# A change to a kernel

A Trainium2 kernel in Tile. Each change is traced through the code before it is run; then its result is given, and at the end why.

## The inputs

From the reference program:

~~~python
D_MODEL = 2048
BATCH = 1
SEQ = 256
DEPTH = 2
N_MIXERS = 3
N_HGRN_LAYERS = (DEPTH + N_MIXERS - 1) // N_MIXERS
DEEPNORM_ALPHA = (2 * DEPTH) ** 0.25
DEEPNORM_BETA = (8 * DEPTH) ** -0.25
LN_EPS = 1e-5
RMS_EPS = 1e-6
ROPE_THETA = 500000.0
ROPE_FRACTION = 4
HG_HEAD_DIM = 128
HG_HEADS = D_MODEL // HG_HEAD_DIM
HG_CHUNK = 64
NSA_HEAD_DIM = 128
NSA_HEADS = D_MODEL // NSA_HEAD_DIM
NSA_KV_GROUPS = 4
CMP_BLOCK = 32
CMP_STRIDE = 16
CMP_HIDDEN = 256
SLC_BLOCK = 64
SLC_TOPK = 16
NSA_WINDOW = 512
NSA_Q_BLOCK = 64
FORCE_BONUS = 1.0e4
SWA_HEAD_DIM = 64
SWA_HEADS = D_MODEL // SWA_HEAD_DIM
SWA_KV_HEADS = 4
SWA_WINDOW = 128
HG_IN = 4 * D_MODEL
NSA_IN = NSA_HEADS * NSA_HEAD_DIM + 6 * NSA_KV_GROUPS * NSA_HEAD_DIM + 3 * NSA_HEADS + D_MODEL
SWA_IN = SWA_HEADS * SWA_HEAD_DIM + 2 * SWA_KV_HEADS * SWA_HEAD_DIM + D_MODEL
kernel_name = "hybrid_hgrn2_nsa_swa_sink_deepnorm"
F32 = jnp.float32
_drawn_inputs = setup_inputs
def setup_inputs(seed: int = 0) -> dict:
    key = jax.random.key(seed)
    ks = iter(jax.random.split(key, 48))
    D = D_MODEL
    def dense(fan_in, fan_out, scale=1.0):
        return jax.random.normal(next(ks), (fan_in, fan_out), F32) * (fan_in ** -0.5) * scale
    def gain(n):
        return 1.0 + 0.02 * jax.random.normal(next(ks), (n,), F32)
    def small(shape):
        return 0.02 * jax.random.normal(next(ks), shape, F32)
    x = jax.random.normal(next(ks), (BATCH, SEQ, D), F32)
    positions = (jax.random.randint(next(ks), (BATCH, 1), 0, 4096, dtype=jnp.int32)
                 + jnp.arange(SEQ, dtype=jnp.int32)[None, :])
    hgrn_lb_logits = 0.5 * jax.random.normal(next(ks), (N_HGRN_LAYERS, D), F32)
    cmp_in = CMP_BLOCK * NSA_HEAD_DIM
    return {
        "x": x,
        "positions": positions,
        "hgrn_lb_logits": hgrn_lb_logits,
        "l0_w_in": dense(D, HG_IN),
        "l0_g_norm": gain(D),
        "l0_w_out": dense(D, D, DEEPNORM_BETA),
        "l0_ln_g": gain(D),
        "l0_ln_b": small((D,)),
        "l1_w_in": dense(D, NSA_IN),
        "l1_cmp_pos_k": small((CMP_BLOCK, NSA_HEAD_DIM)),
        "l1_cmp_w1_k": dense(cmp_in, CMP_HIDDEN),
        "l1_cmp_w2_k": dense(CMP_HIDDEN, NSA_HEAD_DIM),
        "l1_cmp_pos_v": small((CMP_BLOCK, NSA_HEAD_DIM)),
        "l1_cmp_w1_v": dense(cmp_in, CMP_HIDDEN),
        "l1_cmp_w2_v": dense(CMP_HIDDEN, NSA_HEAD_DIM),
        "l1_w_out": dense(D, D, DEEPNORM_BETA),
        "l1_ln_g": gain(D),
        "l1_ln_b": small((D,)),
        "l2_w_in": dense(D, SWA_IN),
        "l2_sinks": 0.5 * jax.random.normal(next(ks), (SWA_HEADS,), F32),
        "l2_w_out": dense(D, D, DEEPNORM_BETA),
        "l2_ln_g": gain(D),
        "l2_ln_b": small((D,)),
        "l3_w_in": dense(D, HG_IN),
        "l3_g_norm": gain(D),
        "l3_w_out": dense(D, D, DEEPNORM_BETA),
        "l3_ln_g": gain(D),
        "l3_ln_b": small((D,)),
    }
def setup_inputs(seed=0):
    import zlib
    import numpy as np
    out = dict(_drawn_inputs(seed))
    spreads = {}
    factors = {'l0_g_norm': 8.0,
     'l0_ln_g': 2.789,
     'l0_ln_b': 2.793,
     'l1_cmp_pos_k': 8.0,
     'l1_cmp_w1_k': 5.047,
     'l1_cmp_w2_k': 4.818,
     'l1_cmp_pos_v': 35.147,
     'l1_ln_g': 8.414,
     'l1_ln_b': 8.214}
    for name, (base, spread) in spreads.items():
        noise = np.random.default_rng([zlib.crc32(name.encode()), seed]).standard_normal(out[name].shape)
        drawn = base * np.exp(spread * noise) if base else spread * noise
        out[name] = __import__('jax').numpy.asarray(drawn.astype(out[name].dtype))
    for name, factor in factors.items():
        out[name] = (out[name] * factor).astype(out[name].dtype)
    return out
~~~

## The kernel

This version passes the check below.

~~~python
import math
from contextlib import ExitStack
import concourse.bass as bass
import concourse.tile as tile
from concourse import mybir
from concourse._compat import with_exitstack
F32 = mybir.dt.float32
F32R = mybir.dt.float32r
I32 = mybir.dt.int32
AF = mybir.ActivationFunctionType
OP = mybir.AluOpType
AX = mybir.AxisListType
PSUM = bass.MemoryType.PSUM
DRAM = bass.MemoryType.DRAM
D = 2048
S = 256
NT = S // 128
KT = D // 128
KG = KT // 4
DEPTH = 2
ALPHA = (2 * DEPTH) ** 0.25
LN_EPS = 1e-5
RMS_EPS = 1e-6
SCALE = 128.0 ** -0.5
NEG = -1.0e30
NB = S // 16 - 1
ORDER = list(range(7)) + list(range(14, 6, -1))
AHEAD = 300
WARM = 8
PT = 2
INV_FREQ = [1.0, 0.44036659598350525, 0.1939227432012558, 0.08539710193872452,
            0.03760603070259094, 0.016560440883040428, 0.007292664609849453,
            0.0032114461064338684, 0.0014142135623842478, 0.0006227724370546639,
            0.00027424818836152554, 0.00012076973507646471, 5.3182957344688475e-05,
            2.34199997066753e-05, 1.0313385246263351e-05, 4.541670477919979e-06]
TP1 = 6.28125
TP2 = 254.0 / 2 ** 17
TP3 = 2 * math.pi - TP1 - TP2
ROUND = 12582912.0
BLOCKS = list(range(16)) + list(range(31, 15, -1))
C_Q, C_KC, C_VC, C_KS, C_VS, C_KW, C_VW, C_G, C_Z = (
    0, 2048, 2560, 3072, 3584, 4096, 4608, 5120, 5168)
@with_exitstack
def trunk(ctx, tc, a, out):
    nc = tc.nc
    pe, act, dve, pool = nc.tensor, nc.scalar, nc.vector, nc.gpsimd
    x = a["x"].rearrange("o s d -> (o s) d")
    xt = a["xT"].rearrange("(k p) s -> p k s", p=128)
    y = out.rearrange("o s d -> (o s) d")
    consts = ctx.enter_context(tc.tile_pool(name="consts", bufs=1))
    acts = ctx.enter_context(tc.tile_pool(name="acts", bufs=4))
    wts = ctx.enter_context(tc.tile_pool(name="wts", bufs=5, side="right"))
    pj = ctx.enter_context(tc.tile_pool(name="pj", bufs=4, space=PSUM))
    mx = ctx.enter_context(tc.tile_pool(name="mx", bufs=4, space=PSUM))
    dram = ctx.enter_context(tc.tile_pool(name="dram", bufs=1, space=DRAM))
    norm0 = dram.tile([S, D], F32, name="norm0")
    def pjb(shape):
        return pj.tile(shape, F32, name="pjb", tag="pjb")
    def mxb(shape):
        return mx.tile(shape, F32, name="mxb", tag="mxb")
    def split(hi, lo, src):
        act.activation(hi, src, AF.Copy)
        dve.tensor_tensor(lo, src, hi.bitcast(F32), op=OP.subtract)
    ident = consts.tile([128, 128], F32, name="ident")
    pool.memset(ident, 1.0)
    pool.affine_select(ident, ident, pattern=[[-1, 128]], compare_op=OP.is_equal, fill=0.0,
                       base=0, channel_multiplier=1)
    class Pair:
        def __init__(self, name):
            self.hi = [acts.tile([128, 4, S], F32R, name=name + "h") for _ in range(KG)]
            self.lo = [acts.tile([128, 4, S], F32R, name=name + "l") for _ in range(KG)]
        def put(self, g, t, src):
            c = slice(128 * t, 128 * (t + 1))
            split(self.hi[g][:, :, c], self.lo[g][:, :, c], src)
        def at(self, k, c):
            return self.hi[k // 4][:, k % 4, c], self.lo[k // 4][:, k % 4, c]
    def load(w, j, c0, n):
        raw = slot([128, 2, n], F32, "wr", 3, 1)
        nc.sync.dma_start(raw, w[256 * j:256 * (j + 1), c0:c0 + n].rearrange("(k p) n -> p k n", p=128))
        return raw
    def weights(w, j, c0, n):
        return parts(load(w, j, c0, n))
    wide = ExitStack()
    extra = [None]
    turn = {}
    def widen():
        extra[0] = wide.enter_context(tc.tile_pool(name="wide", bufs=3, side="right"))
    def narrow():
        wide.close()
        extra[0] = None
    widen()
    def slot(shape, dtype, name, n, more):
        turn[name] = i = (turn.get(name, -1) + 1) % (n + more)
        p, b = (extra[0], more) if extra[0] and i >= n else (wts, n)
        return p.tile(shape, dtype, name=name, tag=name, bufs=b)
    def parts(raw):
        hi = slot(list(raw.shape), F32R, "wh", 5, 3)
        lo = slot(list(raw.shape), F32R, "wl", 5, 3)
        with tc.high_priority(AHEAD):
            split(hi, lo, raw)
        return hi, lo
    def tok_step(ps, xs, k, t, wh, wl):
        xh, xl = xs.at(k, slice(128 * t, 128 * (t + 1)))
        pe.matmul(ps, xh, wh, start=(k == 0), stop=False)
        pe.matmul(ps, xh, wl, start=False, stop=False)
        pe.matmul(ps, xl, wh, start=False, stop=(k == KT - 1))
    def project(xs, w, c0, also=None, n=512):
        ps = [pjb([128, n]) for _ in range(NT)]
        for j in range(KT // 2):
            hi, lo = weights(w, j, c0, n)
            for kk in range(2):
                for t in range(NT):
                    tok_step(ps[t], xs, 2 * j + kk, t, hi[:, kk], lo[:, kk])
            if also:
                also(j)
        return ps
    def project_by_tile(xs, w, c0, after):
        ps = [pjb([128, 512]) for _ in range(NT)]
        ws = [weights(w, j, c0, 512) for j in range(KT // 2)]
        for t in range(NT):
            for k in range(KT):
                hi, lo = ws[k // 2]
                tok_step(ps[t], xs, k, t, hi[:, k % 2], lo[:, k % 2])
            after(t, ps[t])
    def project_t(xs, w, c0, before=None):
        ps = [pjb([128, 2, S]) for _ in range(2)]
        for j in range(KT // 2):
            hi, lo = before(j) if before else weights(w, j, c0, 512)
            for kk in range(2):
                k = 2 * j + kk
                xh, xl = xs.at(k, slice(0, S))
                for b in range(4):
                    o = ps[b // 2][:, b % 2]
                    c = slice(128 * b, 128 * (b + 1))
                    pe.matmul(o, hi[:, kk, c], xh, start=(k == 0 and b % 2 == 0), stop=False,
                              skip_group_check=True)
                    pe.matmul(o, hi[:, kk, c], xl, start=False, stop=False, skip_group_check=True)
                    pe.matmul(o, lo[:, kk, c], xh, start=False, stop=(k == KT - 1),
                              skip_group_check=True)
        return ps
    def transposed(src):
        ps = mxb([128, 4, 128])
        for i in range(4):
            pe.transpose(ps[:, i], src[:, i], ident)
        return ps
    halves = consts.tile([128, 16], F32, name="halves")
    same = consts.tile([128, 128], I32, name="same")
    lvl = consts.tile([128, 4, NT, 64], I32, name="lvl")
    tri = consts.tile([128, NT, 128], F32, name="tri")
    cmask = consts.tile([128, NT, 16], F32, name="cmask")
    lb = consts.tile([128, KT], F32, name="lb")
    oml = consts.tile([128, KT], F32, name="oml")
    cc = consts.tile([128, NT, 32], F32, name="cc")
    ss = consts.tile([128, NT, 32], F32, name="ss")
    g0c = consts.tile([128, KT], F32, name="g0c")
    b0c = consts.tile([128, KT], F32, name="b0c")
    def rsqrt(o, v):
        pool.tensor_tensor(o, v, halves[:, :v.shape[1]], op=OP.pow)
    def columns(p, src):
        r = p.tile([KT, 128], F32, name="rows")
        nc.gpsimd.dma_start(r, src)
        ps = mxb([128, KT])
        pe.transpose(ps, r, ident[:KT, :KT])
        return ps
    def masks(p):
        pool.memset(halves, -0.5)
        vf = p.tile([128, 128], F32, name="vf")
        pool.memset(vf, 1.0)
        v = vf.rearrange("p (b j) -> p b j", j=8)
        pool.affine_select(v, v, pattern=[[-8, 16], [0, 8]], compare_op=OP.is_ge, fill=0.0,
                           base=0, channel_multiplier=1)
        pool.affine_select(v, v, pattern=[[8, 16], [1, 8]], compare_op=OP.is_ge, fill=0.0,
                           base=0, channel_multiplier=-1)
        dve.tensor_copy(same, vf)
        lvf = p.tile([128, 4, NT, 64], F32, name="lvf")
        pool.memset(lvf, 1.0)
        for i in range(4):
            m = 8 << i
            for t in range(NT):
                v = lvf[:, i, t].rearrange("p (b j) -> p b j", j=m)
                pool.affine_select(v, v, pattern=[[-2 * m, 64 // m], [0, m]], compare_op=OP.is_ge, fill=0.0,
                                   base=-m * t, channel_multiplier=1)
                pool.affine_select(v, v, pattern=[[2 * m, 64 // m], [0, m]], compare_op=OP.is_ge, fill=0.0,
                                   base=m - 1 + m * t, channel_multiplier=-1)
        dve.tensor_copy(lvl, lvf)
        lt = p.tile([128, 3, KT], F32, name="lt")
        dve.tensor_copy(lt[:, 0], columns(p, a["hgrn_lb_logits"].rearrange("l (h d) -> (l h) d", d=128)))
        dve.tensor_tensor(lt[:, 1], lt[:, 0], lt[:, 0], op=OP.subtract)
        act.activation(lt[:, 1], lt[:, 1], AF.Exp)
        dve.reciprocal(lt[:, 2], lt[:, 1])
        dve.tensor_tensor(lt[:, 2], lt[:, 1], lt[:, 2], op=OP.mult)
        dve.tensor_tensor(lb, lt[:, 2], lt[:, 2], op=OP.subtract)
        dve.tensor_scalar(oml, lb, -1.0, 1.0, op0=OP.mult, op1=OP.add)
    def tables(p):
        dve.tensor_copy(g0c, columns(p, a["l0_ln_g"].rearrange("(k d) -> k d", d=128)))
        dve.tensor_copy(b0c, columns(p, a["l0_ln_b"].rearrange("(k d) -> k d", d=128)))
        ti = p.tile([128, NT], I32, name="ti")
        pool.iota(ti, pattern=[[0, NT]], base=0, channel_multiplier=1)
        dve.tensor_scalar(ti[:, 1:2], ti[:, 1:2], 120, None, op0=OP.bitwise_xor)
        tp = p.tile([128, NT], F32, name="tp")
        dve.tensor_copy(tp, ti)
        dve.tensor_scalar(tp[:, 1:2], tp[:, 1:2], 128.0, None, op0=OP.add)
        tr = p.tile([128, NT, 128], I32, name="tr")
        pool.iota(tr[:, 0], pattern=[[1, 128]], base=0, channel_multiplier=0)
        pool.iota(tr[:, 1].rearrange("p (b j) -> p b j", j=8), pattern=[[-8, 16], [1, 8]], base=248,
                  channel_multiplier=0)
        trf = p.tile([128, NT, 128], F32, name="trf")
        dve.tensor_copy(trf, tr)
        last = p.tile([128, 16], F32, name="last")
        for i, n in enumerate(ORDER + [10 ** 6]):
            pool.memset(last[:, i:i + 1], 16.0 * n + 31.0)
        for t in range(NT):
            dve.tensor_scalar(tri[:, t], trf[:, t], tp[:, t:t + 1], NEG, op0=OP.is_gt, op1=OP.mult)
            dve.tensor_scalar(cmask[:, t], last, tp[:, t:t + 1], NEG, op0=OP.is_gt, op1=OP.mult)
        pi = p.tile([128, NT], I32, name="pi")
        nc.gpsimd.dma_start(pi, a["positions"].rearrange("o (t p) -> p (o t)", p=128))
        pf = p.tile([128, NT], F32, name="pf")
        dve.tensor_copy(pf, pi)
        fr = p.tile([128, 16], F32, name="fr")
        for i, f in enumerate(INV_FREQ):
            pool.memset(fr[:, i:i + 1], f)
        ang = p.tile([128, NT, 16], F32, name="ang")
        kr = p.tile([128, NT, 16], F32, name="kr")
        sn = p.tile([128, NT, 16], F32, name="sn")
        for t in range(NT):
            dve.tensor_scalar(ang[:, t], fr, pf[:, t:t + 1], None, op0=OP.mult)
        dve.tensor_scalar(kr, ang, 1.0 / (2 * math.pi), ROUND, op0=OP.mult, op1=OP.add)
        dve.tensor_scalar(kr, kr, ROUND, None, op0=OP.subtract)
        for c in (TP1, TP2, TP3):
            dve.scalar_tensor_tensor(ang, kr, -c, ang, op0=OP.mult, op1=OP.add)
        dve.tensor_scalar(ang, ang, 3.1415925, -3.1415925, op0=OP.min, op1=OP.max)
        act.activation(ss[:, :, 16:32], ang, AF.Sin)
        act.activation(sn, ang, AF.Sin, scale=0.5)
        dve.tensor_scalar(ss[:, :, 0:16], ss[:, :, 16:32], -1.0, None, op0=OP.mult)
        dve.tensor_tensor(sn, sn, sn, op=OP.mult)
        for c in (0, 16):
            dve.tensor_scalar(cc[:, :, c:c + 16], sn, -2.0, 1.0, op0=OP.mult, op1=OP.add)
    w0 = a["l0_w_in"]
    xT = Pair("a")
    with tc.tile_pool(name="start", bufs=4) as start:
        idle = start.tile([128, 128], F32, name="idle", bufs=1)
        dve.memset(idle, 0.0)
        ps = mxb([128, 128])
        for _ in range(WARM):
            pe.matmul(ps, idle, idle, start=True, stop=True)
        loaded = {}
        def fetch(j):
            xr = start.tile([128, 2, S], F32, name="xr")
            raw = slot([128, 2, 512], F32, "wr", 3, 1)
            for c in (slice(0, 1), slice(1, 2)) if j == 0 else (slice(0, 2),):
                nc.sync.dma_start(xr[:, c], xt[:, 2 * j:2 * j + 2][:, c])
                nc.sync.dma_start(raw[:, c], w0[256 * j:256 * (j + 1), D:D + 512].rearrange(
                    "(k p) n -> p k n", p=128)[:, c])
            loaded[j] = xr, raw
        def before(j):
            if j == 0:
                fetch(0)
                fetch(1)
            if j + 2 < KT // 2:
                fetch(j + 2)
            xr, raw = loaded.pop(j)
            hi, lo = slot([128, 2, 512], F32R, "wh", 5, 3), slot([128, 2, 512], F32R, "wl", 5, 3)
            xh, xl = (v[j // 2][:, 2 * (j % 2):2 * (j % 2) + 2] for v in (xT.hi, xT.lo))
            for c in (slice(0, 1), slice(1, 2)) if j == 0 else (slice(0, 2),):
                split(xh[:, c], xl[:, c], xr[:, c])
                split(hi[:, c], lo[:, c], raw[:, c])
            return hi, lo
        first = project_t(xT, w0, D, before=before)
    with tc.tile_pool(name="setup", bufs=1) as setup:
        masks(setup)
    oT = Pair("b")
    def recurrence(g, m0, ad, pf, pq):
        f = m0.tile([128, 4, S], F32, name="f")
        kf = m0.tile([128, 4, S], F32, name="kf")
        q0 = m0.tile([128, 4, S], F32, name="q0")
        qf = m0.tile([128, 4, S], F32, name="qf")
        for i in range(2):
            act.activation(f[:, 2 * i:2 * i + 2], pf[i], AF.Sigmoid)
            act.activation(kf[:, 2 * i:2 * i + 2], pf[i], AF.Sigmoid, scale=-1.0)
        for i in range(2):
            act.activation(q0[:, 2 * i:2 * i + 2], pq[i], AF.Copy)
        for h in range(4):
            n = 4 * g + h
            dve.tensor_scalar(f[:, h], f[:, h], oml[:, n:n + 1], lb[:, n:n + 1], op0=OP.mult, op1=OP.add)
            dve.tensor_scalar(kf[:, h], kf[:, h], oml[:, n:n + 1], None, op0=OP.mult)
        wd = m0.tile([128, 4, S], F32, name="wd")
        iw = m0.tile([128, 4, S], F32, name="iw")
        qd = m0.tile([128, 4, S], F32, name="qd")
        dve.tensor_scalar(qd, f, 2.0 ** -27, None, op0=OP.max)
        fb, wb, ib, qb = (v.rearrange("p h (b j) -> p (h b) j", j=8) for v in (qd, wd, iw, qd))
        kb, q0b = (v.rearrange("p h (b j) -> p (h b) j", j=8) for v in (kf, q0))
        pool.memset(wb[:, :, 3:4], 1.0)
        dve.tensor_copy(wb[:, :, 2:5:2], fb[:, :, 3:5])
        dve.tensor_tensor(wb[:, :, 1:6:4], wb[:, :, 2:5:2], fb[:, :, 2:6:3], op=OP.mult)
        dve.tensor_tensor(wb[:, :, 0:7:6], wb[:, :, 1:6:4], fb[:, :, 1:7:5], op=OP.mult)
        dve.tensor_tensor(wb[:, :, 7], wb[:, :, 6], fb[:, :, 7], op=OP.mult)
        dve.reciprocal(iw, wd)
        dve.tensor_tensor(qb[:, :, 0:4], q0b[:, :, 0:4], ib[:, :, 0:4], op=OP.mult)
        dve.tensor_tensor(qb[:, :, 4:8], q0b[:, :, 4:8], wb[:, :, 4:8], op=OP.mult)
        dve.tensor_tensor(wb[:, :, 0:4], kb[:, :, 0:4], wb[:, :, 0:4], op=OP.mult)
        dve.tensor_tensor(wb[:, :, 4:8], kb[:, :, 4:8], ib[:, :, 4:8], op=OP.mult)
        for t in range(NT):
            ps = mxb([128, 4, 128])
            for h in range(4):
                c = slice(128 * t, 128 * (t + 1))
                pe.matmul(ps[:, h], wd[:, h, c], qd[:, h, c], start=True, stop=True)
            dve.copy_predicated(ad[:, t], same[:, None, :].to_broadcast([128, 4, 128]), ps)
        dve.tensor_tensor(qf, q0, f, op=OP.mult)
        fm = f.rearrange("p h s -> p (h s)")
        for i in range(7):
            m = 1 << i
            n = 4 * S // (2 * m)
            fv = fm.rearrange("p (b r) -> p b r", r=2)
            if i < 3:
                qv = qf.rearrange("p h (b r j) -> p (h b) r j", r=2, j=m)
                kv = kf.rearrange("p h (b r j) -> p (h b) r j", r=2, j=m)
                dve.tensor_tensor(qv[:, :, 1], qv[:, :, 1], fv[:, :, 0, None].to_broadcast([128, n, m]),
                                  op=OP.mult)
                dve.tensor_tensor(kv[:, :, 0], kv[:, :, 0], fv[:, :, 1, None].to_broadcast([128, n, m]),
                                  op=OP.mult)
            else:
                nb = 64 // m
                qv = qf.rearrange("p h (t b r j) -> p h t b r j", t=NT, r=2, j=m)
                kv = kf.rearrange("p h (t b r j) -> p h t b r j", t=NT, r=2, j=m)
                ft = fm.rearrange("p (h t b r) -> p h t b r", h=4, t=NT, r=2)
                km = m0.tile([128, 4, nb, 2, m], F32, name="km", bufs=2)
                for t in range(NT):
                    act.activation(km[:, :, :, t], kv[:, :, t, :, t], AF.Copy)
                ps = mxb([128, 4, NT, nb, m])
                for h in range(4):
                    qh = qf[:, h]
                    later = bass.AP(tensor=qh.tensor, offset=qh.offset + m,
                                    ap=[qh.ap[0], [128 - m, NT], [2 * m, nb], [1, m]])
                    pe.matmul(ps[:, h], km[:, h].rearrange("p b r j -> p (b r j)"), later, start=True,
                              stop=True)
                for t in range(NT):
                    dve.copy_predicated(
                        ad[:, t].rearrange("p h (b r j) -> p h b r j", r=2, j=m)[:, :, :, 1 - t],
                        lvl[:, i - 3, t].rearrange("p (b j) -> p b j", j=m)[:, None].to_broadcast(
                            [128, 4, nb, m]), ps[:, :, t])
                    earlier = ft[:, :, t, :, t, None].to_broadcast([128, 4, nb, m])
                    later = ft[:, :, t, :, 1 - t, None].to_broadcast([128, 4, nb, m])
                    if i < 6 or t == 1:
                        dve.tensor_tensor(qv[:, :, t, :, 1 - t], qv[:, :, t, :, 1 - t], earlier, op=OP.mult)
                    if i < 6 or t == 0:
                        dve.tensor_tensor(kv[:, :, t, :, t], kv[:, :, t, :, t], later, op=OP.mult)
            if i < 6:
                fn = m0.tile([128, n], F32, name=f"f{i}")
                dve.tensor_tensor(fn, fv[:, :, 0], fv[:, :, 1], op=OP.mult)
                fm = fn
        ps = mxb([128, 4, 128])
        for h in range(4):
            pe.matmul(ps[:, h], kf[:, h, 0:128], qf[:, h, 128:256], start=True, stop=True)
        ao = m0.tile([128, 4, 128], F32, name="ao")
        act.activation(ao, ps, AF.Copy)
        return ao
    def gated(g, m0, ad, ao, v, gz):
        for t in range(NT):
            po = mxb([128, 4, 128])
            for h in range(4):
                c = slice(128 * h, 128 * (h + 1))
                if t:
                    pe.matmul(po[:, h], ao[:, h], v[:, 0, c], start=True, stop=False)
                pe.matmul(po[:, h], ad[:, t, h], v[:, t, c], start=not t, stop=True)
            sq = m0.tile([128, 4, 128], F32, name="sq")
            st = m0.tile([128, 3, 4], F32, name="st", bufs=2)
            act.activation(sq, po, AF.Square)
            dve.tensor_reduce(st[:, 0], sq, axis=AX.X, op=OP.add)
            dve.tensor_scalar(st[:, 1], st[:, 0], 1.0 / 128, RMS_EPS, op0=OP.mult, op1=OP.add)
            rsqrt(st[:, 2], st[:, 1])
            og = m0.tile([128, 4, 128], F32, name="og")
            for h in range(4):
                dve.scalar_tensor_tensor(og[:, h], po[:, h], st[:, 2, h:h + 1], gz[:, t, h], op0=OP.mult,
                                         op1=OP.mult)
            oT.put(g, t, transposed(og))
    with tc.tile_pool(name="m0", bufs=1) as m0:
        ad = m0.tile([128, NT, 4, 128], F32, name="ad")
        pool.memset(ad, 0.0)
        for g in range(4):
            c0 = 512 * g
            pf = project_t(xT, w0, D + c0) if g else first
            pq = project_t(xT, w0, c0)
            ao = recurrence(g, m0, ad, pf, pq)
            pv = project(xT, w0, 2 * D + c0)
            v = m0.tile([128, NT, 512], F32, name="v")
            for t in range(NT):
                act.activation(v[:, t], pv[t], AF.Copy)
            gn = m0.tile([128, 512], F32, name="gn")
            nc.gpsimd.dma_start(gn, a["l0_g_norm"][None, c0:c0 + 512].to_broadcast([128, 512]))
            pz = project(xT, w0, 3 * D + c0)
            gz = m0.tile([128, NT, 4, 128], F32, name="gz")
            for t in range(NT):
                z = gz[:, t].rearrange("p h d -> p (h d)")
                act.activation(z, pz[t], AF.Silu)
                pool.tensor_tensor(z, z, gn, op=OP.mult)
            gated(g, m0, ad, ao, v, gz)
    with tc.tile_pool(name="more", bufs=1) as more:
        tables(more)
    def moments(p, hb, stats, t):
        mv = p.tile([128, 4], F32, name="mv")
        dve.bn_aggr(mv[:, 0:2], stats[:, t])
        dve.tensor_scalar(mv[:, 2:3], mv[:, 1:2], LN_EPS, None, op0=OP.add)
        rsqrt(mv[:, 3:4], mv[:, 2:3])
        return mv
    hT = Pair("a")
    with tc.tile_pool(name="n0", bufs=2) as n0:
        hb = n0.tile([128, NT, D], F32, name="hb", bufs=1)
        stats = n0.tile([128, NT, 4, 6], F32, name="stats", bufs=1)
        for c in range(4):
            cs = slice(512 * c, 512 * (c + 1))
            xr = n0.tile([128, NT, 512], F32, name="xr")
            nc.gpsimd.dma_start(xr, x[:, cs].rearrange("(t p) d -> p t d", p=128))
            def residual(t, ps, c=c, cs=cs, xr=xr):
                dve.scalar_tensor_tensor(hb[:, t, cs], xr[:, t], ALPHA, ps, op0=OP.mult, op1=OP.add)
                dve.bn_stats(stats[:, t, c], hb[:, t, cs])
            def finish(t, ps):
                residual(t, ps)
                mv = moments(n0, hb, stats, t)
                for g in range(KG):
                    h = hb[:, t, 512 * g:512 * (g + 1)]
                    dve.tensor_scalar(h, h, mv[:, 0:1], mv[:, 3:4], op0=OP.subtract, op1=OP.mult)
                    ps = transposed(h.rearrange("p (k d) -> p k d", d=128))
                    h1 = n0.tile([128, 4, 128], F32, name="h1")
                    for k in range(4):
                        n = 4 * g + k
                        act.activation(h1[:, k], ps[:, k], AF.Identity, scale=g0c[:, n:n + 1],
                                       bias=b0c[:, n:n + 1])
                    hT.put(g, t, h1)
                nc.gpsimd.dma_start(norm0[128 * t:128 * (t + 1), :], hb[:, t])
            if c < 3:
                for t, ps in enumerate(project(oT, a["l0_w_out"], 512 * c)):
                    residual(t, ps)
            else:
                project_by_tile(oT, a["l0_w_out"], 512 * c, finish)
    w1 = a["l1_w_in"]
    oT = Pair("b")
    def split2(pair, at, src):
        split(pair[0][at], pair[1][at], src)
    def three(o, a, b, start, stop):
        pe.matmul(o, a[0], b[0], start=start, stop=False)
        pe.matmul(o, a[0], b[1], start=False, stop=False)
        pe.matmul(o, a[1], b[0], start=False, stop=stop)
    def rotary(p, t, ps):
        q = p.tile([128, 4, 128], F32, name="qr")
        act.activation(q, ps.rearrange("p (h d) -> p h d", d=128), AF.Copy)
        r = p.tile([128, 2, 4, 32], F32, name="rot", bufs=1)
        c = cc[:, t, None, :].to_broadcast([128, 4, 32])
        s = ss[:, t, None, :].to_broadcast([128, 4, 32])
        pool.tensor_tensor(r[:, 0], q[:, :, 0:32], c, op=OP.mult)
        pool.tensor_tensor(r[:, 1, :, 0:16], q[:, :, 16:32], s[:, :, 0:16], op=OP.mult)
        pool.tensor_tensor(r[:, 1, :, 16:32], q[:, :, 0:16], s[:, :, 16:32], op=OP.mult)
        pool.tensor_tensor(q[:, :, 0:32], r[:, 0], r[:, 1], op=OP.add)
        return q
    class Compression:
        def __init__(self, p, which):
            self.p, self.which = p, which
        def flatten(self, src):
            pos = self.p.tile([32, 128], F32, name="pos")
            nc.gpsimd.dma_start(pos, a["l1_cmp_pos_" + self.which])
            self.w2 = self.p.tile([128, 2, 128], F32, name="w2", bufs=2)
            nc.gpsimd.dma_start(self.w2, a["l1_cmp_w2_" + self.which].rearrange("(b p) n -> p b n", p=128))
            pp = mxb([128, 32])
            pe.transpose(pp, pos, ident[:32, :32])
            pT = self.p.tile([128, 32], F32, name="pT")
            dve.tensor_copy(pT, pp)
            self.hi = self.p.tile([128, 32, 4 * NB], F32R, name="flh", bufs=2)
            self.lo = self.p.tile([128, 32, 4 * NB], F32R, name="fll", bufs=2)
            c = src.rearrange("p g (c a j) -> p a j g c", a=2, j=8)
            for i in range(2):
                fl = self.p.tile([128, 16, 4, NB], F32, name="fl")
                for b0, n, c0 in (((0, 7, 0), (14, 1, 7), (7, 7, 9)), ((0, 7, 1), (7, 8, 8)))[i]:
                    for k in range(2):
                        o = fl[:, 8 * k:8 * k + 8, :, b0:b0 + n]
                        v = c[:, 1 - k if c0 > 7 else k, :, :, c0:c0 + n]
                        dve.tensor_tensor(o, v, pT[:, 16 * i + 8 * k:16 * i + 8 * k + 8, None, None]
                                          .to_broadcast([128, 8, 4, n]), op=OP.add)
                ls = slice(16 * i, 16 * i + 16)
                split(self.hi[:, ls], self.lo[:, ls], fl.rearrange("p l g n -> p l (g n)"))
        def step(self, i):
            if i == 0:
                self.ps = mxb([4 * NB, 256])
            raw = slot([128, 4, 256], F32, "wr", 3, 1)
            nc.sync.dma_start(raw, a["l1_cmp_w1_" + self.which][512 * i:512 * (i + 1), :].rearrange(
                "(l p) n -> p l n", p=128))
            wh, wl = parts(raw)
            for k in range(4):
                l = 4 * i + k
                pe.matmul(self.ps, self.hi[:, l], wh[:, k], start=(l == 0), stop=False)
                pe.matmul(self.ps, self.hi[:, l], wl[:, k], start=False, stop=False)
                pe.matmul(self.ps, self.lo[:, l], wh[:, k], start=False, stop=(l == 31))
        def hidden(self):
            h = self.p.tile([4 * NB, 256], F32, name="hid")
            act.activation(h, self.ps, AF.Silu)
            ps = mxb([128, 2, 4 * NB])
            for b in range(2):
                pe.transpose(ps[:, b], h[:, 128 * b:128 * (b + 1)], ident[:4 * NB, :4 * NB])
            hT = self.p.tile([128, 2, 4 * NB], F32, name="hidT")
            dve.tensor_copy(hT, ps)
            return hT
    def key_projection(c0, i, also=None):
        for t, ps in enumerate(project(hT, w1, c0, also)):
            o = 16 + 256 * t + 128 * i
            split2(keys, (slice(None), slice(None), slice(o, o + 128)), transposed(rotary(cp, t, ps)))
    def value_projection(c0, i, also=None):
        for t, ps in enumerate(project(hT, w1, c0, also)):
            split2(vals, (slice(None), t, i), ps)
    with tc.tile_pool(name="cmp", bufs=1) as cp:
        xk = cp.tile([128, 4, S], F32, name="xk")
        def key_tile(t, ps):
            act.activation(xk[:, :, 128 * t:128 * (t + 1)], transposed(rotary(cp, t, ps)), AF.Copy)
        project_by_tile(hT, w1, C_KC, key_tile)
        narrow()
        attention = ctx.enter_context(ExitStack())
        kv_pool = attention.enter_context(tc.tile_pool(name="kv", bufs=1, side="right"))
        keys = [kv_pool.tile([128, 4, 528], F32R, name=f"keys{i}") for i in range(2)]
        vals = [kv_pool.tile([128, NT, 2, 512], F32R, name=f"vals{i}") for i in range(2)]
        vcb = [kv_pool.tile([16, 512], F32R, name=f"vcb{i}") for i in range(2)]
        gates = kv_pool.tile([128, NT, 48], F32, name="gates")
        ck = Compression(cp, "k")
        ck.flatten(xk)
        xv = cp.tile([128, 4, S], F32, name="xv")
        for i, ps in enumerate(project_t(hT, w1, C_VC)):
            act.activation(xv[:, 2 * i:2 * i + 2], ps, AF.Copy)
        cv = Compression(cp, "v")
        cv.flatten(xv)
        key_projection(C_KS, 0, ck.step)
        h = ck.hidden()
        ps = mxb([128, 4, NB])
        for b in range(2):
            pe.matmul(ps, ck.w2[:, b], h[:, b].rearrange("p (g n) -> p g n", n=NB), start=(b == 0), stop=(b == 1))
        kb = cp.tile([128, 4, 16], F32, name="kb")
        pool.memset(kb, 0.0)
        act.activation(kb[:, :, 0:NB], ps, AF.Copy)
        split2(keys, (slice(None), slice(None), slice(0, 16)), kb)
        value_projection(C_VS, 0, cv.step)
        h = cv.hidden()
        ps = mxb([16, 4, 128])
        for n in range(4):
            for b in range(2):
                pe.matmul(ps[:NB, n], h[:, b, NB * n:NB * (n + 1)], cv.w2[:, b], start=(b == 0), stop=(b == 1))
        split2(vcb, slice(0, NB), ps[:NB].rearrange("p g d -> p (g d)"))
        key_projection(C_KW, 1)
        n = (512 + 48) // 2
        for t, ps in enumerate(project(hT, w1, C_VW, n=n)):
            split2(vals, (slice(None), t, 1, slice(0, n)), ps)
        for t, ps in enumerate(project(hT, w1, C_VW + n, n=n)):
            split2(vals, (slice(None), t, 1, slice(n, 512)), ps[:, 0:512 - n])
            act.activation(gates[:, t], ps[:, 512 - n:n], AF.Sigmoid)
    at = attention.enter_context(tc.tile_pool(name="at", bufs=2))
    def scores(g, t, q):
        qT = [at.tile([128, 4, 128], F32R, name=f"qT{i}") for i in range(2)]
        split2(qT, slice(None), transposed(q))
        n = t + 1
        ps = []
        for h0 in (0, 2):
            p = at.tile([128, 2, 16 + 256 * n], F32, name=f"p{t}")
            pw = p[:, :, 16:].rearrange("p h (j i s) -> p h j i s", i=2, s=128)
            ps.append((p, pw))
            for h in range(2):
                qh = [v[:, h0 + h] for v in qT]
                b = mxb([128, 16 + 256])
                three(b, qh, [v[:, g, 0:272] for v in keys], True, True)
                dve.tensor_tensor(p[:, h, 0:16], b[:, 0:16], cmask[:, t], op=OP.add)
                if t:
                    act.activation(p[:, h, 16:272], b[:, 16:272], AF.Copy)
                    b = mxb([128, 16 + 256])
                    three(b[:, 16:272], qh, [v[:, g, 272:528] for v in keys], True, True)
                dve.tensor_tensor(pw[:, h, t], b[:, 16:272].rearrange("p (i s) -> p i s", i=2),
                                  tri[:, t, None, :].to_broadcast([128, 2, 128]), op=OP.add)
            st = at.tile([128, 3, 3, 2], F32, name="st")
            top, total, fac = st[:, 0], st[:, 1], st[:, 2]
            dve.tensor_reduce(top[:, 0], p[:, :, 0:16], axis=AX.X, op=OP.max)
            for i in range(2):
                dve.tensor_reduce(top[:, 1 + i], pw[:, :, :, i], axis=AX.XY, op=OP.max)
            dve.tensor_scalar(top, top, -1.0e20, -SCALE, op0=OP.max, op1=OP.mult)
            for h in range(2):
                act.activation(p[:, h, 0:16], p[:, h, 0:16], AF.Exp, bias=top[:, 0, h:h + 1], scale=SCALE,
                               accum_out=total[:, 0, h:h + 1])
                for i in range(2):
                    act.activation(pw[:, h, :, i], pw[:, h, :, i], AF.Exp, bias=top[:, 1 + i, h:h + 1],
                                   scale=SCALE, accum_out=total[:, 1 + i, h:h + 1])
            dve.tensor_scalar(total, total, 1.0e-30, None, op0=OP.max)
            dve.reciprocal(fac, total)
            gs = gates[:, t].rearrange("p (i h) -> p i h", i=3)[:, :, 4 * g + h0:4 * g + h0 + 2]
            dve.tensor_tensor(fac, fac, gs, op=OP.mult)
            dve.tensor_tensor(p[:, :, 0:16], p[:, :, 0:16], fac[:, 0, :, None].to_broadcast([128, 2, 16]),
                              op=OP.mult)
            for i in range(2):
                for j in range(n):
                    dve.tensor_tensor(pw[:, :, j, i], pw[:, :, j, i],
                                      fac[:, 1 + i, :, None].to_broadcast([128, 2, 128]), op=OP.mult)
        return ps
    def values(g, t, ps):
        b = mxb([16, 4, 128])
        for h in range(4):
            pe.transpose(b[:, h], ps[h // 2][0][:, h % 2, 0:16], ident)
        pc = [at.tile([16, 4, 128], F32R, name=f"pc{i}", bufs=1) for i in range(2)]
        split2(pc, slice(None), b)
        pt = []
        for j in range(t + 1):
            for i in range(2):
                b = mxb([128, 4, 128])
                for h in range(4):
                    pe.transpose(b[:, h], ps[h // 2][1][:, h % 2, j, i], ident)
                o = [at.tile([128, 4, 128], F32R, name=f"pt{k}", bufs=PT) for k in range(2)]
                split2(o, slice(None), b)
                pt.append((j, i, o))
        c = slice(128 * g, 128 * (g + 1))
        po = mxb([128, 4, 128])
        three(po, [v[:NB, c] for v in vcb], [v[:NB] for v in pc], True, False)
        for j, i, o in pt:
            three(po, [v[:, j, i, c] for v in vals], o, False, (j, i) == (t, 1))
        o = at.tile([128, 4, 128], F32, name="o", bufs=4)
        act.activation(o, po, AF.Copy)
        return o
    def query(g):
        pq = project(hT, w1, C_Q + 512 * g)
        q = [rotary(at, t, pq[t]) for t in range(NT)]
        ps = [scores(g, t, q[t]) for t in range(NT)]
        return [values(g, t, ps[t]) for t in range(NT)]
    def gate(g, os):
        for i, ps in enumerate(project_t(hT, w1, C_Z + 512 * g)):
            zT = at.tile([128, 2, S], F32, name="zT", bufs=1)
            act.activation(zT, ps, AF.Silu)
            for t in range(NT):
                o = os[t][:, 2 * i:2 * i + 2]
                dve.tensor_tensor(o, o, zT[:, :, 128 * t:128 * (t + 1)], op=OP.mult)
        for t in range(NT):
            oT.put(g, t, os[t])
    gate(0, query(0))
    gate(1, query(1))
    os2, os3 = query(2), query(3)
    gate(2, os2)
    gate(3, os3)
    xs = []
    for c in range(4):
        cs = slice(512 * c, 512 * (c + 1))
        xr = acts.tile([128, NT, 512], F32, name="xr", tag="ah")
        nc.gpsimd.dma_start(xr, norm0[:, cs].rearrange("(t p) d -> p t d", p=128))
        gb = acts.tile([128, 2, 512], F32, name="gb", tag="al")
        for i, name in enumerate(("l0_ln_g", "l0_ln_b")):
            nc.gpsimd.dma_start(gb[:, i], a[name][None, cs].to_broadcast([128, 512]))
        for t in range(NT):
            pool.tensor_tensor(xr[:, t], xr[:, t], gb[:, 0], op=OP.mult)
            pool.tensor_tensor(xr[:, t], xr[:, t], gb[:, 1], op=OP.add)
        xs.append(xr)
    attention.close()
    n1 = ctx.enter_context(tc.tile_pool(name="n1", bufs=2))
    hb = n1.tile([128, NT, D], F32, name="hb", bufs=1)
    stats = n1.tile([128, NT, 4, 6], F32, name="stats", bufs=1)
    def row(name):
        r = n1.tile([128, D], F32, name=name, bufs=1)
        nc.sync.dma_start(r, a[name][None, :].to_broadcast([128, D]))
        return r
    for c in range(4):
        cs = slice(512 * c, 512 * (c + 1))
        def residual(t, ps, c=c, cs=cs, xr=xs[c]):
            dve.scalar_tensor_tensor(hb[:, t, cs], xr[:, t], ALPHA, ps, op0=OP.mult, op1=OP.add)
            dve.bn_stats(stats[:, t, c], hb[:, t, cs])
        def finish(t, ps):
            residual(t, ps)
            mv = moments(n1, hb, stats, t)
            with tc.manual_schedule(engines={mybir.EngineType.DVE}):
                for g in range(4):
                    gs = slice(512 * g, 512 * (g + 1))
                    h = hb[:, t, gs]
                    dve.scalar_tensor_tensor(h, h, mv[:, 0:1], g1[:, gs], op0=OP.subtract, op1=OP.mult)
                    dve.scalar_tensor_tensor(h, h, mv[:, 3:4], b1[:, gs], op0=OP.mult, op1=OP.add)
                    nc.sync.dma_start(y[128 * t:128 * (t + 1), gs], h)
        if c < 3:
            for t, ps in enumerate(project(oT, a["l1_w_out"], 512 * c)):
                residual(t, ps)
            if c == 1:
                widen()
                g1, b1 = row("l1_ln_g"), row("l1_ln_b")
        else:
            project_by_tile(oT, a["l1_w_out"], 512 * c, finish)
    wide.close()
_INS = ["x", "xT", "positions", "hgrn_lb_logits", "l0_w_in", "l0_g_norm", "l0_w_out", "l0_ln_g", "l0_ln_b",
        "l1_w_in", "l1_cmp_pos_k", "l1_cmp_w1_k", "l1_cmp_w2_k", "l1_cmp_pos_v", "l1_cmp_w1_v",
        "l1_cmp_w2_v", "l1_w_out", "l1_ln_g", "l1_ln_b"]
def kernel(**inputs):
    import numpy as np
    import concourse.bacc as bacc
    from concourse.bass_utils import run_bass_kernel_spmd
    def reorder(v, axis):
        shape = v.shape
        v = v.reshape(shape[:axis] + (S // 8, 8) + shape[axis + 1:])
        return np.take(v, BLOCKS, axis=axis).reshape(shape)
    nc = bacc.Bacc("TRN2", target_bir_lowering=False, num_devices=1)
    arrays, args = {}, {}
    for name in _INS:
        v = np.asarray(inputs["x" if name == "xT" else name])
        if name in ("x", "xT", "positions"):
            v = reorder(v, 1)
        v = np.ascontiguousarray(v[0].T if name == "xT" else v)
        arrays[f"in_{name}_dram"] = v
        args[name] = nc.dram_tensor(f"in_{name}_dram", v.shape, mybir.dt.from_np(v.dtype),
                                    kind="ExternalInput").ap()
    out = nc.dram_tensor("out_0_dram", (1, S, D), F32, kind="ExternalOutput").ap()
    with tile.TileContext(nc, schedule_with_timeline_sim=True) as tc:
        trunk(tc, args, out)
    r = run_bass_kernel_spmd(nc, [arrays], core_ids=[0])
    return reorder(np.asarray(r.results[0]["out_0_dram"]), 1)
~~~

## The check

Each version is built for the chip and then run in the instruction-level simulator with its race detector on. The run must end, and the outputs must be finite and agree with the reference within bounds. A version can fail by a data race, a semaphore race, a deadlock, NaN or inf, wrong values, a read of memory that it has not written, or a refusal by the build. The simulator fills memory that was never written with NaN and refuses most reads of bytes that still belong to an earlier tile. Tile gives a tile its slot at its first write; tiles of one tag take their slots in the order in which the code first writes them, while other ready work may be reordered; a deadlock over slots is found when the kernel is built.

## Change 1, to the kernel above

~~~diff
--- before.py
+++ after.py
@@ -505,7 +505,7 @@
         for t, ps in enumerate(project(hT, w1, c0, also)):
             split2(vals, (slice(None), t, i), ps)
     with tc.tile_pool(name="cmp", bufs=1) as cp:
-        xk = cp.tile([128, 4, S], F32, name="xk")
+        xk = cp.tile([128, 4, S], F32, name="xk", tag="xk")
         def key_tile(t, ps):
             act.activation(xk[:, :, 128 * t:128 * (t + 1)], transposed(rotary(cp, t, ps)), AF.Copy)
         project_by_tile(hT, w1, C_KC, key_tile)
@@ -514,7 +514,10 @@
         kv_pool = attention.enter_context(tc.tile_pool(name="kv", bufs=1, side="right"))
         keys = [kv_pool.tile([128, 4, 528], F32R, name=f"keys{i}") for i in range(2)]
         vals = [kv_pool.tile([128, NT, 2, 512], F32R, name=f"vals{i}") for i in range(2)]
-        vcb = [kv_pool.tile([16, 512], F32R, name=f"vcb{i}") for i in range(2)]
+        vcb = kv_pool.tile([128, 512], F32R, name="vcb")
+        pcs = [kv_pool.tile([128, 2, 2, 64], F32R, name=f"pcs{i}") for i in range(NT)]
+        for v in pcs:
+            act.activation(v, ident[:, 0:1, None, None].to_broadcast([128, 2, 2, 64]), AF.Copy, scale=0.0)
         gates = kv_pool.tile([128, NT, 48], F32, name="gates")
         ck = Compression(cp, "k")
         ck.flatten(xk)
@@ -534,11 +537,20 @@
         split2(keys, (slice(None), slice(None), slice(0, 16)), kb)
         value_projection(C_VS, 0, cv.step)
         h = cv.hidden()
-        ps = mxb([16, 4, 128])
+        hs = cp.tile([128, 2, 4, 8, 16], F32, name="hs", tag="xk")
+        pool.memset(hs, 0.0)
+        for b in range(2):
+            dve.tensor_copy(hs[:, b, :, :, 0:NB], h[:, b].rearrange("p (g n) -> p g n", n=NB)[:, :, None, :]
+                            .to_broadcast([128, 4, 8, NB]))
+        ps = mxb([128, 4, 128])
         for n in range(4):
             for b in range(2):
-                pe.matmul(ps[:NB, n], h[:, b, NB * n:NB * (n + 1)], cv.w2[:, b], start=(b == 0), stop=(b == 1))
-        split2(vcb, slice(0, NB), ps[:NB].rearrange("p g d -> p (g d)"))
+                pe.matmul(ps[:, n], hs[:, b, n].rearrange("p r n -> p (r n)"), cv.w2[:, b],
+                          start=(b == 0), stop=(b == 1))
+        ps = ps.rearrange("p g d -> p (g d)")
+        act.activation(vcb, ps, AF.Copy)
+        for r in (slice(32, 64), slice(96, 128)):
+            dve.tensor_tensor(vcb[r], ps[r], vcb[r].bitcast(F32), op=OP.subtract)
         key_projection(C_KW, 1)
         n = (512 + 48) // 2
         for t, ps in enumerate(project(hT, w1, C_VW, n=n)):
@@ -583,19 +595,23 @@
             dve.reciprocal(fac, total)
             gs = gates[:, t].rearrange("p (i h) -> p i h", i=3)[:, :, 4 * g + h0:4 * g + h0 + 2]
             dve.tensor_tensor(fac, fac, gs, op=OP.mult)
-            dve.tensor_tensor(p[:, :, 0:16], p[:, :, 0:16], fac[:, 0, :, None].to_broadcast([128, 2, 16]),
-                              op=OP.mult)
+            c = p[:, :, 0:16]
+            dve.tensor_tensor(c, c, fac[:, 0, :, None].to_broadcast([128, 2, 16]), op=OP.mult)
+            o = pcs[t][:, h0 // 2]
+            act.activation(o.rearrange("p h (j n) -> p h j n", n=32)[:, :, :, 0:16],
+                           c[:, :, None, :].to_broadcast([128, 2, 2, 16]), AF.Copy)
+            dve.tensor_tensor(o[:, :, 16:32], c, o[:, :, 0:16].bitcast(F32), op=OP.subtract)
             for i in range(2):
                 for j in range(n):
                     dve.tensor_tensor(pw[:, :, j, i], pw[:, :, j, i],
                                       fac[:, 1 + i, :, None].to_broadcast([128, 2, 128]), op=OP.mult)
         return ps
     def values(g, t, ps):
-        b = mxb([16, 4, 128])
-        for h in range(4):
-            pe.transpose(b[:, h], ps[h // 2][0][:, h % 2, 0:16], ident)
-        pc = [at.tile([16, 4, 128], F32R, name=f"pc{i}", bufs=1) for i in range(2)]
-        split2(pc, slice(None), b)
+        b = mxb([128, 2, 128])
+        for i in range(2):
+            pe.transpose(b[:, i], pcs[t][:, i].rearrange("p h n -> p (h n)").bitcast(F32), ident)
+        pc = at.tile([128, 2, 128], F32R, name="pc")
+        act.activation(pc, b, AF.Copy)
         pt = []
         for j in range(t + 1):
             for i in range(2):
@@ -607,9 +623,11 @@
                 pt.append((j, i, o))
         c = slice(128 * g, 128 * (g + 1))
         po = mxb([128, 4, 128])
-        three(po, [v[:NB, c] for v in vcb], [v[:NB] for v in pc], True, False)
-        for j, i, o in pt:
-            three(po, [v[:, j, i, c] for v in vals], o, False, (j, i) == (t, 1))
+        for n, (j, i, o) in enumerate(pt):
+            three(po, [v[:, j, i, c] for v in vals], o, n == 0, (j, i) == (t, 1))
+            for h in range(4) if n == 0 else ():
+                r = slice(64 * (h % 2), 64 * (h % 2) + 64)
+                pe.matmul(po[:, h], vcb[r, c], pc[r, h // 2], start=False, stop=False, skip_group_check=True)
         o = at.tile([128, 4, 128], F32, name="o", bufs=4)
         act.activation(o, po, AF.Copy)
         return o
@@ -661,11 +679,17 @@
             residual(t, ps)
             mv = moments(n1, hb, stats, t)
             with tc.manual_schedule(engines={mybir.EngineType.DVE}):
-                for g in range(4):
-                    gs = slice(512 * g, 512 * (g + 1))
+                for g in range(8):
+                    gs = slice(512 * (g % 4), 512 * (g % 4 + 1))
                     h = hb[:, t, gs]
-                    dve.scalar_tensor_tensor(h, h, mv[:, 0:1], g1[:, gs], op0=OP.subtract, op1=OP.mult)
-                    dve.scalar_tensor_tensor(h, h, mv[:, 3:4], b1[:, gs], op0=OP.mult, op1=OP.add)
+                    if g < 4:
+                        dve.scalar_tensor_tensor(h, h, mv[:, 0:1], g1[:, gs], op0=OP.subtract, op1=OP.mult)
+                        continue
+                    if g < 6:
+                        act.activation(h, h, AF.Copy, scale=mv[:, 3:4])
+                        pool.tensor_tensor(h, h, b1[:, gs], op=OP.add)
+                    else:
+                        dve.scalar_tensor_tensor(h, h, mv[:, 3:4], b1[:, gs], op0=OP.mult, op1=OP.add)
                     nc.sync.dma_start(y[128 * t:128 * (t + 1), gs], h)
         if c < 3:
             for t, ps in enumerate(project(oT, a["l1_w_out"], 512 * c)):
~~~

### Trace

1. Inventory by hunk.
 - `xk` gets `tag="xk"` in `cp`.
 - `vcb` becomes one [128,512] F32R tile. Two `pcs` tiles [128,2,2,64] are added and initialised on ACT.
 - `hs` [128,2,4,8,16] takes tag "xk". The compressed-value matmuls now fill all 128 partitions, and `vcb` is built by one ACT write and two DVE writes.
 - `scores` writes `pcs[t]` from columns 0:16 of `p`.
 - `values` transposes `pcs[t]` twice and copies the result to `pc`.
 - The compressed part of `po` becomes four matmuls after the first `three`, on partition slices `r`.
 - `finish` goes to eight trips, with two chunks on ACT and Pool.

2. Space and slots. The old `vcb` pair reserved 2×2048 B. The new `vcb` takes 2048 B and `pcs` 2×1024 B, so `kv` does not change. `hs` is 1024 floats, 4096 B, and `xk` is 4·256·4 = 4096 B, so the shared slot is the same size. `pc` was 2×2048 B and is now 2×1024 B. Does the `hs` slot wait on something later than itself? The last reader of `xk` is `ck.flatten(xk)`, traced well before `pool.memset(hs, 0.0)`. No cycle arises.

3. `hs` contents. `h[:, b]` is [128,60], viewed as [128,4,15] and repeated to [128,4,8,15]; the output slice `0:NB` has the same shape. Column 15 of each repeat stays 0 from the memset. For n=0, `hs[:, b, 0]` flattens to [128,128], with output row 16r+m holding block m for m<15 and zero for m=15. Each group n runs b=0 with start and b=1 with stop before n+1 opens, so the bit clear by the next start harms nothing finished. The output `ps[:, n]` is [128,128], and four of them fill one 2 KiB bank.

4. `vcb` contents. ACT writes the rounded value to rows 0..127. DVE then does `vcb[r] = ps[r] - vcb[r]` for rows 32..63 and 96..127. One input is PSUM and one SBUF, all starting in one quadrant, and the in-place access is elementwise. Rows 0-31 and 64-95 hold high parts; rows 32-63 and 96-127 hold low parts. Every row is written before use.

5. `pcs` contents. Initialisation reads `ident`, finite and written at the start, with scale 0.0, giving zeros in all 64 columns. In `scores`, `o` is [128,2,64]; the `(j n)` view with n=32 writes columns 0:16 and 32:48 with the rounded `c`. Then `o[:, :, 16:32]` receives `c` minus the rounded value. Columns 48:64 remain zero. The products per head are high·high (0:16), high V·low P (16:32), low V·high P (32:48) and low V·zero (48:64). These are the three terms of `three`. Reusing the local name `c` disturbs no later line in `scores`.

6. Reuse of `pcs[t]`. `query` traces scores(0), scores(1), values(0), values(1). Group g+1 writes `pcs[0]` after the transposes of group g were traced. Both are accesses to one tile, so the tracked write-after-read edge covers them. The rewrite touches only columns 0:48, and the zeros survive.

7. Transposes. `pcs[t][:, i]` flattens to [128,128] and lands in `b[:, i]` with partition 64·h+n. `pc` copies it to F32R; the values were already rounded. For head h, `r` is 0:64 when h is even and 64:128 when odd, and `pc[r, h // 2]` selects the right pair. The K=64 slices of `vcb` and `pc` start on the same partition. Shapes are [64,128] by [64,128] into `po[:, h]` [128,128].

8. Flags of `po`. At n=0 `three(..., n == 0, ...)` starts on the whole bank and sets the bits in all 512 columns. The four `start=False` matmuls then add. For t=0, `pt` has two entries and (0,1) stops; for t=1, four entries and (1,1) stops. Accumulation arithmetic is correct if the writes land one after the other.

9. Do they? Head 0 reads partitions 0..63, so it occupies the array's upper row groups. Head 1 reads 64..127, the other row groups. Head 2 returns to 0..63 and head 3 to 64..127. All four write `po`, one bank, all four quadrants, with nothing between them on the PE queue.
 The Trainium skill's tensor-engine page says that matmuls in distinct row groups run concurrently, starting about 4 ns apart. A 128-column matmul streams for at least 53 ns, so head 0 and head 1 overlap.

10. Does disjointness of columns save it? Head 0 writes columns 0..127 and head 1 writes 128..255. The Trainium skill's PSUM page states that different row tiles may not access one bank at the same time and that software must synchronise them. It reports two such TensorE writes to one bank × quadrant raising `PSUM_COLLISION` from four fp32 columns up. The addresses being different does not help. Completion in program order does not help either, since the writes overlap while streaming.

11. Does any printed line order them? `skip_group_check=True` only drops a group check. No semaphore wait or other engine stands between h=0 and h=1. Tile gives two TensorE instructions queue order only, and that is not enough across row tiles. The earlier code used `v[:NB, c]`, all from partition 0, so it had only one row position at this spot. The first pair occurs in `values(0, 0, ...)` and then in every call.

12. Remaining hunk, `finish`. Trips 0..3 do the DVE subtract and multiply by `g1`, then `continue`. Trips 4 and 5 multiply by `mv[:, 3:4]` on ACT and add `b1` on Pool, all SBUF operands. Trips 6 and 7 use the old DVE form. Chunk indices are `g % 4`, so each of the four chunks is finished and stored once. The DVE order under the manual schedule is 0,1,2,3,6,7, and none needs ACT or Pool results. The values equal the old ones to rounding.

13. Weighing. Layout, zero padding, slots, space and the final normalisation hold. The one fault found is the pair of row tiles at partitions 0 and 64 writing the same `po` bank back to back, unordered on every schedule that keeps them adjacent. The remaining doubt is whether the check's race detector models concurrency of row tiles; if it does not, the values come out right. The forecast is a PSUM bank conflict in the first `values` call.

Verdict before the run: it fails with a data race (chance of passing: 32 in 100).

### Result

The version failed with a data race.

~~~text
PsumBankConflict: PSUM bank conflict (core 0): PE WRITE(mxb_6846) and the earlier PE WRITE(mxb_6846) both use PSUM bank 4, partitions 0-31, and nothing orders them: the earlier instruction is PE instruction #4188 and engine PE is only synchronized with PE instructions through #4160. PSUM collision: two Tensor Engine matmuls from different row tiles (stationary operands at SBUF partitions 0 and 64, tiling mode 64x128) write the same PSUM bank quadrant (partitions 0-127 and 0-127) without ordering. The PE array runs different row tiles of one tiling mode concurrently; on trn2 this is NRT error 1004 (PSUM_COLLISION) at 4 or more fp32 columns per matmul and silently wrong sums at 1-2 columns.
Prior Instruction I-6850 :  PE Matmult out=[dt.float32@mxb_6846_set:[[512, 128], [1, 128]]] in=[dt.float32r@pc_6826_set:[[256, 64], [1, 128]], dt.float32r@vcb_5058_set:[[512, 64], [1, 128]]] start_tensor_calc=False stop_tensor_calc=False tile_size=(64, 128) tile_position=(0, 0) 
Current Instruction I-6851 :  PE Matmult out=[dt.float32@mxb_6846_set+128:[[512, 128], [1, 128]]] in=[dt.float32r@pc_6826_set+16384:[[256, 64], [1, 128]], dt.float32r@vcb_5058_set+32768:[[512, 64], [1, 128]]] start_tensor_calc=False stop_tensor_calc=False tile_size=(64, 128) tile_position=(64, 0) 
~~~

## Trying a fix

Steps 9 to 11 found this: I-6850 reads `vcb` and `pc` from partition 0, I-6851 from partition 64, and both write `mxb_6846`, the `po` bank. A repair needs one row position; padding `pc` with zeros permits one full-K matmul for all heads.

~~~diff
--- before.py
+++ after.py
@@ -611,6 +611,9 @@
         for i in range(2):
             pe.transpose(b[:, i], pcs[t][:, i].rearrange("p h n -> p (h n)").bitcast(F32), ident)
-        pc = at.tile([128, 2, 128], F32R, name="pc")
-        act.activation(pc, b, AF.Copy)
+        pc = at.tile([128, 4, 128], F32R, name="pc")
+        for h in range(2):
+            for k in range(2):
+                r = slice(64 * k, 64 * k + 64)
+                act.activation(pc[r, h:4:2], b[r], AF.Copy, scale=1.0 if h == k else 0.0)
         pt = []
         for j in range(t + 1):
@@ -626,7 +629,6 @@
         for n, (j, i, o) in enumerate(pt):
             three(po, [v[:, j, i, c] for v in vals], o, n == 0, (j, i) == (t, 1))
-            for h in range(4) if n == 0 else ():
-                r = slice(64 * (h % 2), 64 * (h % 2) + 64)
-                pe.matmul(po[:, h], vcb[r, c], pc[r, h // 2], start=False, stop=False, skip_group_check=True)
+            if n == 0:
+                pe.matmul(po, vcb[:, c], pc, start=False, stop=False)
         o = at.tile([128, 4, 128], F32, name="o", bufs=4)
         act.activation(o, po, AF.Copy)
~~~

All 128 rows feed one matmul into `po`, so no pair of row tiles remains. Even heads keep rows 0..63 and odd heads rows 64..127; the other half is a finite value times 0.0, so heads do not mix. `pc` grows to 2×2048 B, equal to the original pair's 4096 B. The risks are the stepped head slice and a fault hidden later, chiefly in `finish`; both look small. Chance of passing: 88 in 100.

The patched version passed the check.

The pass confirms that the single matmul over all 128 rows removes the conflict, and that the zero-padded `pc` keeps the heads apart; the patched version was not run on a chip. The patch cures the fault. Before the run it was said that a repair "needs one row position"; that is too strict. A separate PSUM bank for each row tile, or a completion wait between matmuls from different row tiles, would also keep the writes apart. Against change 1 the patch gives up the overlap of the two row tiles, takes 2048 B more in `at`, and fills `pc` with four ACT writes in place of one. The `finish` hunk was not tested alone.

## Why change 1 failed

The deciding rule is in the message and in the Trainium skill's PSUM page: different row tiles of one tiling mode run concurrently and may not write one bank × quadrant at once. Before the change the compressed term went through `three` with operands from partition 0, so one row position served all heads.

A chip would be harmed too: the page reports error 1004 at four or more fp32 columns, and each per-head matmul of the failing version writes 128. This kernel was not run on a chip.

The trace in hindsight. The fault was reached by the right cause; steps 9 to 11 decided it. Step 12 is false where it says of the DVE trips "none needs ACT or Pool results": trips 6 and 7 read `mv[:, 3:4]`, which `rsqrt` writes with `pool.tensor_tensor`. That does not create a cycle, because `moments` is traced before the loop and its Pool work waits on none of those trips. The result settles the doubt in step 13: the checker does model concurrent row tiles. The pass of the patched version agrees with the space sums, the `pcs` layout and the flag counts, which also hold on recount. No second fault showed.

To carry over. When a change slices a matmul's contraction so that operands start at different partitions, check whether matmuls from different row tiles write the same PSUM bank and quadrant with nothing but queue order between them. Within one tiling mode, queue order and disjoint columns do not protect them; a completion wait, separate banks or a single row position does.
